# A change to a kernel

A Trainium2 kernel in Tile. Each change is traced through the code before it is run; then its result is given, and at the end why.

## The inputs

From the reference program:

~~~python
D_MODEL = 1024
BATCH = 1
SEQ = 2048
DEPTH = 1
CHUNK = 64
D_MLSTM = D_MODEL // 2
D_POOL = D_MODEL - D_MLSTM
N_HEADS = 4
HEAD_DIM = D_MLSTM // N_HEADS
CONV_WIDTH = 4
POOL_WINDOWS = (2, 4, 8, 16)
N_POOL_GROUPS = len(POOL_WINDOWS)
POOL_GROUP_DIM = D_POOL // N_POOL_GROUPS
N_EXPERT_GROUPS = 4
EXPERTS_PER_GROUP = 8
N_EXPERTS = N_EXPERT_GROUPS * EXPERTS_PER_GROUP
TOP_K = 2
D_EXPERT = D_MODEL // 2
MOE_BLOCK = 128
EPS = 1e-6
COL_U = 0
COL_V = COL_U + D_MLSTM
COL_O = COL_V + D_MLSTM
COL_I = COL_O + D_MLSTM
COL_F = COL_I + N_HEADS
COL_P = COL_F + N_HEADS
IN_COLS = COL_P + D_POOL
kernel_name = "hybrid_mlstm_pool_hmoe_block"
_drawn_inputs = setup_inputs
def setup_inputs(seed: int = 0) -> dict:
    key = jax.random.key(seed)
    ks = jax.random.split(key, 28)
    L = DEPTH
    def nrm(k, shape, scale):
        return jax.random.normal(k, shape, jnp.float32) * scale
    return {
        'x': nrm(ks[0], (BATCH, SEQ, D_MODEL), 1.0),
        'c': nrm(ks[1], (BATCH, D_MODEL), 1.0),
        'ada_w': nrm(ks[2], (L, D_MODEL, 6 * D_MODEL), D_MODEL ** -0.5),
        'ada_b': nrm(ks[3], (L, 6 * D_MODEL), 0.02),
        'norm1_g': 1.0 + nrm(ks[4], (L, D_MODEL), 0.02),
        'w_in': nrm(ks[5], (L, D_MODEL, IN_COLS), D_MODEL ** -0.5),
        'conv_w': nrm(ks[6], (L, CONV_WIDTH, D_MLSTM), CONV_WIDTH ** -0.5),
        'conv_b': nrm(ks[7], (L, D_MLSTM), 0.02),
        'w_q': nrm(ks[8], (L, N_HEADS, HEAD_DIM, HEAD_DIM), HEAD_DIM ** -0.5),
        'w_k': nrm(ks[9], (L, N_HEADS, HEAD_DIM, HEAD_DIM), HEAD_DIM ** -0.5),
        'b_igate': nrm(ks[10], (L, N_HEADS), 0.1),
        'b_fgate': jnp.linspace(3.0, 6.0, N_HEADS, dtype=jnp.float32)[None, :] + nrm(ks[11], (L, N_HEADS), 0.1),
        'mlstm_norm_g': 1.0 + nrm(ks[12], (L, D_MLSTM), 0.02),
        'mlstm_skip': 1.0 + nrm(ks[13], (L, D_MLSTM), 0.1),
        'w_pool': nrm(ks[14], (L, N_POOL_GROUPS, POOL_GROUP_DIM, POOL_GROUP_DIM), POOL_GROUP_DIM ** -0.5),
        'b_pool': nrm(ks[15], (L, D_POOL), 0.02),
        'pool_scale': 1.0 + nrm(ks[16], (L, D_POOL), 0.1),
        'w_out': nrm(ks[17], (L, D_MODEL, D_MODEL), D_MODEL ** -0.5),
        'norm2_g': 1.0 + nrm(ks[18], (L, D_MODEL), 0.02),
        'w_router_group': nrm(ks[19], (L, D_MODEL, N_EXPERT_GROUPS), D_MODEL ** -0.5),
        'b_router_group': nrm(ks[20], (L, N_EXPERT_GROUPS), 0.01),
        'w_router_expert': nrm(ks[21], (L, D_MODEL, N_EXPERTS), D_MODEL ** -0.5),
        'b_router_expert': nrm(ks[22], (L, N_EXPERTS), 0.01),
        'w_expert_gate': nrm(ks[23], (L, N_EXPERTS, D_MODEL, D_EXPERT), D_MODEL ** -0.5),
        'w_expert_up': nrm(ks[24], (L, N_EXPERTS, D_MODEL, D_EXPERT), D_MODEL ** -0.5),
        'w_expert_down': nrm(ks[25], (L, N_EXPERTS, D_EXPERT, D_MODEL), D_EXPERT ** -0.5),
        'final_g': 1.0 + nrm(ks[26], (D_MODEL,), 0.02),
    }
def setup_inputs(seed=0):
    import zlib
    import numpy as np
    out = dict(_drawn_inputs(seed))
    spreads = {}
    factors = {'b_igate': 200.0,
     'mlstm_norm_g': 3.791,
     'b_pool': 3.513,
     'b_router_group': 14.089,
     'b_router_expert': 15.047,
     'final_g': 21.64,
     'norm2_g': 2.682}
    for name, (base, spread) in spreads.items():
        noise = np.random.default_rng([zlib.crc32(name.encode()), seed]).standard_normal(out[name].shape)
        drawn = base * np.exp(spread * noise) if base else spread * noise
        out[name] = jnp.asarray(drawn.astype(out[name].dtype))
    for name, factor in factors.items():
        out[name] = (out[name] * factor).astype(out[name].dtype)
    return out
~~~

## The kernel

This version passes the check below. Parts that the changes do not touch are left out, as marked.

~~~python
from contextlib import ExitStack
import concourse.bass as bass
import concourse.tile as tile
from concourse import mybir
from concourse.bass import ds
from concourse._compat import with_exitstack
F32 = mybir.dt.float32
F32R = mybir.dt.float32r
BF16 = mybir.dt.bfloat16
I32 = mybir.dt.int32
AF = mybir.ActivationFunctionType
OP = mybir.AluOpType
AX = mybir.AxisListType
PSUM = bass.MemoryType.PSUM
DRAM = bass.MemoryType.DRAM
P = 128
T = 2048
D = 1024
DM = 512
NH = 4
DH = 128
EPS = 1e-6
NE = 32
NGR = 4
EPG = 8
DE = 512
KT = D // P
CH = 512
NT = CH // P
NC = T // CH
CAP = T
BIG = 3.0e38
COL_U, COL_V, COL_O, COL_I, COL_P = 0, 512, 1024, 1536, 1544
WINDOWS = (2, 4, 8, 16)
HALO = 15
NB = 3
def bc(ap, shape):
    return ap.to_broadcast(shape)
def row_ap(ap, n, parts=P):
    return bass.AP(tensor=ap.tensor, offset=ap.offset, ap=[[0, parts], [1, n]])
@with_exitstack
def body(ctx, tc, x, c, ada_w, ada_b, norm1_g, w_in, conv_w, conv_b, w_q, w_k, b_igate, b_fgate,
# ... lines 43 to 45 left out
    V, S, G, PE, SP = nc.vector, nc.scalar, nc.gpsimd, nc.tensor, nc.sync
    x2 = x.rearrange("b s d -> (b s) d")
    o2 = out.rearrange("b s d -> (b s) d")
    dram = ctx.enter_context(tc.tile_pool(name="dram", bufs=1, space=DRAM))
    acc = dram.tile([T, D], F32, name="acc")
    h2d = dram.tile([T, D], F32, name="h2d")
    table = dram.tile([NE * CAP, 2], F32, name="table")
    const = ctx.enter_context(tc.tile_pool(name="const", bufs=1))
    ident = const.tile([P, P], F32, name="ident")
    V.memset(ident, 1.0)
    G.affine_select(ident, ident, pattern=[[-1, P]], compare_op=OP.is_equal, fill=0.0, base=0, channel_multiplier=1)
    gfd = dram.tile([1, D], F32, name="gfd")
    mad = dram.tile([NC, 2, NH, 2, NT // 2, P], F32, name="mad")
    base_e = const.tile([P, NE], F32, name="base_e")
    G.iota(base_e, pattern=[[CAP, NE]], base=0, channel_multiplier=0, allow_small_or_imprecise_dtypes=True)
    carry = const.tile([P, NE], F32, name="carry")
    V.tensor_copy(carry, base_e)
    cnt_i = const.tile([P, NE], I32, name="cnt_i")
    def rsqrt(pool, v, shape, name):
        y = pool.tile(shape, F32, name=name)
        t = pool.tile(shape, F32, name=name + "_t")
        V.tensor_scalar(y.bitcast(I32), v.bitcast(I32), -0.5, 1597463007.0, op0=OP.mult, op1=OP.add)
        for _ in range(3):
            V.scalar_tensor_tensor(t, v, -0.5, y, op0=OP.mult, op1=OP.mult)
            V.tensor_tensor(t, t, y, op=OP.mult)
            V.scalar_tensor_tensor(y, t, 1.5, y, op0=OP.add, op1=OP.mult)
        return y
    def split(hi, lo, src, lo_eng=None):
        S.activation(hi, src, AF.Copy)
        (lo_eng or V).tensor_tensor(lo, src, hi.bitcast(F32), op=OP.subtract)
    with ExitStack() as actx:
        ca = actx.enter_context(tc.tile_pool(name="ca", bufs=1))
        wk = actx.enter_context(tc.tile_pool(name="wk", bufs=2))
        small = actx.enter_context(tc.tile_pool(name="small", bufs=2))
        ps = actx.enter_context(tc.tile_pool(name="ps", bufs=4, space=PSUM))
        def big(shape):
            return ps.tile(shape, F32, name="big", tag="big", bufs=4)
        def sm(shape):
            return ps.tile(shape, F32, name="sm", tag="sm", bufs=4)
        cc = ca.tile([P, KT], F32, name="cc")
        SP.dma_start(cc, c.rearrange("b (p j) -> p (b j)", p=P))
        n1 = ca.tile([P, KT], F32, name="n1")
        SP.dma_start(n1, norm1_g[0].rearrange("(p j) -> p j", p=P))
        ab = ca.tile([P, 2, KT], F32, name="ab")
        SP.dma_start(ab, bass.AP(tensor=ada_b.tensor, offset=ada_b.offset, ap=[[KT, P], [D, 2], [1, KT]]))
        silc = ca.tile([P, KT], F32, name="silc")
        S.activation(silc, cc, AF.Silu)
        ones = ca.tile([P, P], F32, name="ones")
        V.memset(ones, 1.0)
        A1 = ca.tile([P, KT], F32, name="A1")
        B1 = ca.tile([P, KT], F32, name="B1")
        A2 = ca.tile([P, D], F32, name="A2")
        B2 = ca.tile([P, D], F32, name="B2")
        gate_a = ca.tile([P, D], F32, name="gate_a")
        aw = ada_w[0].rearrange("(p j) n -> p j n", j=KT)
        def ada_sum(six, a):
            for j in range(KT):
                w = wk.tile([P, D], F32, name="adaw", tag="h2", bufs=2)
                SP.dma_start(w, aw[:, j, six * D:(six + 1) * D])
                s = silc[:, j:j + 1]
                if j == 0:
                    V.tensor_scalar(a, w, s, None, op0=OP.mult)
                else:
                    V.scalar_tensor_tensor(a, w, s, a, op0=OP.mult, op1=OP.add)
                yield
        def ada_col(six, dst, bias, g):
            a = wk.tile([P, D], F32, name="adaacc", tag="h2T", bufs=1)
            yield from ada_sum(six, a)
            pc = sm([P, KT])
            for j in range(KT):
                PE.matmul(pc[:, j:j + 1], a[:, j::KT], ones[:, 0:1], start=True, stop=True)
            V.tensor_tensor(dst, pc, bias, op=OP.add)
            if g is not None:
                V.scalar_tensor_tensor(dst, dst, 1.0, g, op0=OP.add, op1=OP.mult)
            yield
        def ada_row(six, dst, g):
            yield from ada_sum(six, dst)
            for hf in range(2):
                s = slice(hf * 512, hf * 512 + 512)
                b = wk.tile([P, 512], F32, name="adab", tag="xrh", bufs=2)
                SP.dma_start(b, row_ap(ada_b[0, six * D + hf * 512:six * D + hf * 512 + 512], 512))
                pr = sm([P, 512])
                PE.matmul(pr, ones, dst[:, s], start=True, stop=True)
                V.tensor_tensor(dst[:, s], pr, b, op=OP.add)
                if g is not None:
                    gr = wk.tile([P, 512], F32, name="adag", tag="x1h", bufs=3)
                    SP.dma_start(gr, row_ap(g[hf * 512:hf * 512 + 512], 512))
                    V.scalar_tensor_tensor(dst[:, s], dst[:, s], 1.0, gr, op0=OP.add, op1=OP.mult)
                yield
        def ada_rest():
            yield from ada_row(2, gate_a, None)
            yield from ada_row(4, A2, norm2_g[0])
            yield from ada_row(3, B2, None)
            gate_f = wk.tile([P, D], F32, name="gate_f", tag="h2T", bufs=1)
            yield from ada_row(5, gate_f, None)
            SP.dma_start(gfd, gate_f[0:1, :])
            yield
        xqs = {}
        def load_x(ch):
            if ch >= NC:
                return
            for t in range(NT):
                xq = wk.tile([P, D], F32, name="xq", bufs=NT)
                r = (ch * NT + t) * P
                SP.dma_start(xq, x2[r:r + P, :])
                xqs[ch, t] = xq
        load_x(0)
        for _ in ada_col(1, A1, ab[:, 1, :], n1):
            pass
        for _ in ada_col(0, B1, ab[:, 0, :], None):
            pass
        wq_s = ca.tile([P, NH, DH], F32, name="wq_s")
        wk_s = ca.tile([P, NH, DH], F32, name="wk_s")
        wp_s = ca.tile([P, NH, DH], F32, name="wp_s")
# ... lines 160 to 163 left out
        vrow = wk.tile([36, P], F32, name="vrow", tag="t2k", bufs=3)
# ... lines 165 to 169 left out
        vec = ca.tile([P, 9, 4], F32, name="vec")
        V.tensor_copy(vec.rearrange("p a b -> p (a b)"), vps)
        cw, cb, ng, sk, bp, pscl = vec[:, 0:4, :], vec[:, 4, :], vec[:, 5, :], vec[:, 6, :], vec[:, 7, :], vec[:, 8, :]
        bps = ca.tile([P, 4], F32, name="bps")
        V.tensor_tensor(bps, bp, pscl, op=OP.mult)
        bi = ca.tile([NH, 1], F32, name="bi")
        bf = ca.tile([NH, 1], F32, name="bf")
        S.dma_start(bi, b_igate.rearrange("l h -> h l"))
        S.dma_start(bf, b_fgate.rearrange("l h -> h l"))
        wif = ca.tile([P, KT, 8], F32, name="wif")
        wi = w_in[0].rearrange("(p j) n -> p j n", j=KT)
        S.dma_start(wif, wi[:, :, COL_I:COL_I + 8])
        wr = ca.tile([P, KT, 36], F32, name="wr")
        S.dma_start(wr[:, :, 0:4], w_rg[0].rearrange("(p j) n -> p j n", j=KT))
        S.dma_start(wr[:, :, 4:36], w_re[0].rearrange("(p j) n -> p j n", j=KT))
        br = ca.tile([P, 36], F32, name="br")
        S.dma_start(br[:, 0:4], row_ap(b_rg, 4))
        S.dma_start(br[:, 4:36], row_ap(b_re, 32))
        pen = ca.tile([P, P], F32, name="pen")
        V.memset(pen, 0.0)
        G.affine_select(pen, pen, pattern=[[1, P]], compare_op=OP.is_ge, fill=1.0e30, base=0, channel_multiplier=-1)
        upper = ca.tile([P, P], BF16, name="upper")
        V.memset(upper, 1.0)
        G.affine_select(upper, upper, pattern=[[1, P]], compare_op=OP.is_gt, fill=0.0, base=0, channel_multiplier=-1)
        onesb = ca.tile([P, P], BF16, name="onesb")
        V.memset(onesb, 1.0)
        one4 = ca.tile([NH, P], F32, name="one4")
        V.memset(one4, 1.0)
        i4m = ca.tile([P, NGR], F32, name="i4m")
        G.iota(i4m, pattern=[[1, NGR]], base=0, channel_multiplier=0, allow_small_or_imprecise_dtypes=True)
        i8m = ca.tile([P, EPG], F32, name="i8m")
        G.iota(i8m, pattern=[[1, EPG]], base=0, channel_multiplier=0, allow_small_or_imprecise_dtypes=True)
        iott = ca.tile([P, T // P], F32, name="iott")
        G.iota(iott, pattern=[[P, T // P]], base=0, channel_multiplier=1, allow_small_or_imprecise_dtypes=True)
        wcor = ca.tile([P, NGR, HALO + 1], F32, name="wcor")
# ... lines 205 to 208 left out
        fill = wk.tile([P, P, 2], F32, name="fill", tag="t2k", bufs=3)
# ... lines 210 to 214 left out
        u = ca.tile([P, NH, 3 + CH], F32, name="u")
        V.memset(u[:, :, 0:3], 0.0)
        uc = ca.tile([P, NH, CH], F32, name="uc")
        pt = ca.tile([P, NH, HALO + CH], F32, name="pt")
        V.memset(pt[:, :, 0:HALO], 0.0)
        so = u[:, :, 3:3 + CH]
        utail = ca.tile([P, NH, 3], F32, name="utail")
        ptail = ca.tile([P, NH, HALO], F32, name="ptail")
        v1 = ca.tile([P, NT, NH, DH + 1], F32, name="v1")
        V.memset(v1[:, :, :, DH:DH + 1], 1.0)
        C = ca.tile([P, NH, DH + 1], F32, name="C")
        V.memset(C, 0.0)
        mx = ca.tile([NH, 1 + CH // 2], F32, name="mx")
        V.memset(mx[:, 0:1], 0.0)
        hh = ca.tile([P, KT, CH], F32R, name="hh")
        hl = ca.tile([P, KT, CH], F32R, name="hl")
        HK = KT // 2
        def mm3(out_, ah, al, bh, bl, first, last):
            PE.matmul(out_, ah, bh, start=first, stop=False)
            PE.matmul(out_, ah, bl, start=False, stop=False)
            PE.matmul(out_, al, bh, start=False, stop=last)
        def unit_list(ch):
            for vh in range(2):
                for kh in range(2):
                    yield "v", vh, kh
            for kind in "upo":
                for g in range(2):
                    for kh in range(2):
                        yield kind, g, kh
            for hf in range(2):
                for kk in (2, 3, 0, 1):
                    yield "w", hf, kk
        cols_of = {"u": COL_U, "p": COL_P, "o": COL_O, "v": COL_V}
        raw_q, unit_q = [], []
        def fetch(spec):
            kind, g, kh = spec
            ks = slice(kh * HK, (kh + 1) * HK)
            if kind == "w":
                raw = wk.tile([P, 2, 512], F32, name="wraw", tag="wraw", bufs=2)
                SP.dma_start(raw, w_out[0, kh * 2 * P:(kh + 1) * 2 * P, g * 512:g * 512 + 512]
                             .rearrange("(i p) n -> p i n", p=P))
            else:
                w = 264 if (kind, g) == ("v", 0) else 256
                raw = wk.tile([P, HK, w], F32, name="wraw", tag="wraw", bufs=2)
                c0 = cols_of[kind] + g * 256
# ... lines 260 to 263 left out
        def prepare():
            raw = raw_q.pop(0)
            hi = wk.tile(list(raw.shape), F32R, name="whi", tag="whi", bufs=2)
            lo = wk.tile(list(raw.shape), F32R, name="wlo", tag="wlo", bufs=2)
            split(hi, lo, raw)
            unit_q.append((hi, lo))
        specs = [s_ for ch in range(NC) for s_ in unit_list(ch)]
        pos = [0, 0]
        def next_unit():
            while pos[0] < len(specs) and pos[0] < pos[1] + 3:
                fetch(specs[pos[0]])
                pos[0] += 1
            while raw_q and len(unit_q) < 2:
                prepare()
                if pos[0] < len(specs):
                    fetch(specs[pos[0]])
                    pos[0] += 1
            pos[1] += 1
            return unit_q.pop(0)
        STEP = 6
        class Counter:
            n = 0
        def tick(n=3):
            Counter.n += n
            if Counter.n >= STEP:
                Counter.n = 0
                return True
            return False
        def in_v(ch, vh, ifc):
            w = 264 if vh == 0 else 256
            pb = [big([P, w]) for _ in range(NT)]
            for kh in range(2):
                hi, lo = next_unit()
                for t in range(NT):
                    for k in range(HK):
                        kk = kh * HK + k
                        mm3(pb[t], hh[:, kk, t * P:(t + 1) * P], hl[:, kk, t * P:(t + 1) * P],
                            hi[:, k, :], lo[:, k, :], kk == 0, kk == KT - 1)
                        if tick(1.5):
                            yield
# ... lines 304 to 307 left out
        def in_w(evac):
            pb = [big([P, CH]) for _ in range(2)]
            for kh in range(2):
                hi, lo = next_unit()
                for b in range(2):
                    for k in range(HK):
                        kk = kh * HK + k
                        mm3(pb[b], hi[:, k, b * P:(b + 1) * P], lo[:, k, b * P:(b + 1) * P],
                            hh[:, kk, :], hl[:, kk, :], kk == 0, kk == KT - 1)
                        if tick():
# ... lines 318 to 320 left out
        def ev_u(b, p_):
            S.activation(u[:, b, 3:3 + CH], p_, AF.Copy)
        def ev_p(b, p_):
            S.activation(pt[:, b, HALO:HALO + CH], p_, AF.Copy)
        def ev_o(b, p_):
            S.activation(so[:, b, :], p_, AF.Tanh, scale=0.5)
            V.tensor_scalar(so[:, b, :], so[:, b, :], 0.5, 0.5, op0=OP.mult, op1=OP.add)
        def out_w(ch, hf, ss, need_y):
            cs = slice(hf * 512, hf * 512 + 512)
            pb = [big([P, 512]) for _ in range(NT)]
            xr = {}
            for n, kk in enumerate((2, 3, 0, 1)):
                if n == 2:
                    need_y()
                hi, lo = next_unit()
                for i in range(2):
                    k = kk * 2 + i
                    src = so[:, k, :] if k < 4 else pt[:, k - 4, HALO:HALO + CH]
                    yh = wk.tile([P, CH], F32R, name="yh", bufs=2)
                    yl = wk.tile([P, CH], F32R, name="yl", bufs=2)
                    split(yh, yl, src)
                    for t in range(NT):
                        mm3(pb[t], yh[:, t * P:(t + 1) * P], yl[:, t * P:(t + 1) * P], hi[:, i, :], lo[:, i, :],
                            n == 0 and i == 0, n == 3 and i == 1)
                        if tick():
                            yield
            for t in range(NT):
                r = (ch * NT + t) * P
                xr = wk.tile([P, 512], F32, name="xrh", bufs=2)
                SP.dma_start(xr, x2[r:r + P, cs])
                x1 = wk.tile([P, 512], F32, name="x1h", bufs=3)
                V.tensor_tensor(x1, pb[t], gate_a[:, cs], op=OP.mult)
                G.tensor_tensor(x1, x1, xr, op=OP.add)
                SP.dma_start(acc[r:r + P, cs], x1)
                junk = wk.tile([P, 512], BF16, name="junk2", bufs=1)
                S.activation(junk, x1, AF.Square, accum_out=ss[:, t, hf:hf + 1])
        def make_hT(ch):
            ss = small.tile([P, NT], F32, name="ss1")
            xs = [xqs[ch, t] for t in range(NT)]
            for t in range(NT):
                junk = wk.tile([P, D], BF16, name="junk", tag="t2k", bufs=3)
# ... lines 362 to 367 left out
            for j in range(KT):
# ... lines 369 to 371 left out
                hf = wk.tile([P, CH], F32, name="hf", tag="t2k", bufs=3)
                S.activation(hf, p_, AF.Identity, scale=A1[:, j:j + 1], bias=B1[:, j:j + 1])
                V.tensor_copy(hh[:, j, :], hf)
                V.tensor_tensor(hl[:, j, :], hf, hh[:, j, :].bitcast(F32), op=OP.subtract)
                yield
        RT = 2
        RW = RT * P
        def rows(ch, ifc, res):
            for t0 in range(0, NT, RT):
# ... lines 381 to 384 left out
                ir = small.tile([NH, RW], F32, name="ir", bufs=1)
                fr = small.tile([NH, RW], F32, name="fr", tag="fr", bufs=1)
                lf = small.tile([NH, RW], F32, name="lf", bufs=1)
                br_ = small.tile([NH, RT, P], F32, name="brow", bufs=1)
                ma = small.tile([NH, 2, RT, P], F32, name="ma", bufs=1)
# ... lines 390 to 408 left out
                ws = small.tile([NH, RT, P], F32, name="wsr", tag="fr", bufs=1)
# ... lines 410 to 421 left out
                cols = small.tile([P, RT, 3, NH], F32, name="cols", bufs=4)
# ... lines 423 to 425 left out
        def conv():
            for h in range(NH):
                V.tensor_scalar(uc[:, h, :], u[:, h, 0:CH], cw[:, 0, h:h + 1], None, op0=OP.mult)
                for j in range(1, 4):
                    V.scalar_tensor_tensor(uc[:, h, :], u[:, h, j:j + CH], cw[:, j, h:h + 1], uc[:, h, :],
                                           op0=OP.mult, op1=OP.add)
                yield
            V.tensor_copy(utail, u[:, :, CH:CH + 3])
            V.tensor_copy(u[:, :, 0:3], utail)
            for h in range(NH):
                S.activation(uc[:, h, :], uc[:, h, :], AF.Silu, bias=cb[:, h:h + 1])
            yield
        def mlstm(ch, res):
            late = None
            for t in range(NT):
                cols = res[t // RT][:, t % RT]
                tk = slice(t * P, (t + 1) * P)
                den = small.tile([P, NH], F32, name="den")
                ssq = small.tile([P, NH], F32, name="ssq")
                bcs = wk.tile([P, NH, 2, P], F32, name="bcs", bufs=2)
# ... lines 446 to 449 left out
                for hp in range(2):
# ... lines 451 to 455 left out
                    qk = wk.tile([P, 4, P], F32, name="qk", bufs=2)
                    S.activation(qk, pqk, AF.Copy)
                    qks.append(qk)
                    Dm = wk.tile([P, 2, P], F32, name="Dm", bufs=2)
# ... lines 460 to 469 left out
                for hp in range(2):
# ... lines 471 to 476 left out
                    qs = wk.tile([P, 2, P], F32, name="qs", bufs=2)
                    V.tensor_tensor(qs, qk[:, 0:2, :], bcs[:, 2 * hp:2 * hp + 2, 1, :], op=OP.mult)
                    V.tensor_tensor(Dm, Dm, psk[:, 0:2, :], op=OP.mult)
                    kw = wk.tile([P, 2, P], F32, name="kw", bufs=2)
# ... lines 481 to 485 left out
                for hp in range(2):
# ... lines 487 to 497 left out
                    nu = wk.tile([P, 2, DH + 1], F32, name="nu", bufs=2)
                    S.activation(nu, pn, AF.Copy)
                    nus.append(nu)
                    for i in range(2):
                        h = 2 * hp + i
                        jk = wk.tile([P, DH], BF16, name="jk", bufs=1)
# ... lines 504 to 509 left out
        def mlstm_end(t, cols, nus, den, ssq):
            tk = slice(t * P, (t + 1) * P)
            V.tensor_tensor(den, den, cols[:, 2, :], op=OP.max)
            V.reciprocal(den, den)
# ... lines 514 to 518 left out
            hn = wk.tile([P, NH, P], F32, name="hn", bufs=1)
# ... lines 520 to 525 left out
            zt = wk.tile([P, NH, P], F32, name="zt", tag="t2k", bufs=3)
# ... lines 527 to 531 left out
        def y_mul():
            for h in range(NH):
                (G if h % 2 else V).tensor_tensor(so[:, h, :], so[:, h, :], uc[:, h, :], op=OP.mult)
            yield
        def pool(ch):
            V.tensor_copy(ptail, pt[:, :, CH:CH + HALO])
            n = HALO + CH
            for g, w in enumerate(WINDOWS):
                s = wk.tile([P, HALO + CH], F32, name="pl0", tag="t2k2", bufs=2)
                V.tensor_tensor(s[:, 1:n], pt[:, g, 1:n], pt[:, g, 0:n - 1], op=OP.add)
                lo, step = 1, 2
                while step < w:
                    s2 = wk.tile([P, HALO + CH], F32, name="pl1", tag="t2k2", bufs=2)
                    V.tensor_tensor(s2[:, lo + step:n], s[:, lo + step:n], s[:, lo:n - step], op=OP.add)
                    lo, step, s = lo + step, step * 2, s2
                if ch == 0:
                    V.tensor_tensor(s[:, HALO:2 * HALO + 1], s[:, HALO:2 * HALO + 1], wcor[:, g, :], op=OP.mult)
                V.scalar_tensor_tensor(s[:, HALO:n], s[:, HALO:n], 1.0 / w, pt[:, g, HALO:n], op0=OP.mult,
                                       op1=OP.subtract)
                py = sm([P, CH])
                PE.matmul(py, wp_s[:, g, :], s[:, HALO:n], start=True, stop=True)
                S.activation(pt[:, g, HALO:n], py, AF.Identity, scale=pscl[:, g:g + 1], bias=bps[:, g:g + 1])
                yield
        def second(ch, ss2):
            ss = small.tile([P, NT], F32, name="ss2s")
# ... lines 557 to 560 left out
            lg = small.tile([P, NT, 36], F32, name="lg")
            for t in range(NT):
                r = (ch * NT + t) * P
                h2 = wk.tile([P, D], F32, name="h2", tag="h2", bufs=2)
# ... lines 565 to 568 left out
                h2T = wk.tile([P, KT, P], F32, name="h2T", bufs=1)
# ... lines 570 to 582 left out
        def first_max(vals, n, iota, name):
            m = small.tile([P, NT, 1], F32, name=name + "m", bufs=1)
            V.tensor_reduce(m, vals, axis=AX.X, op=OP.max)
            k = small.tile([P, NT, n], F32, name=name + "k", bufs=1)
            V.tensor_tensor(k, vals, bc(m, [P, NT, n]), op=OP.is_equal)
            V.scalar_tensor_tensor(k, k, -16.0, bc(iota[:, None, :], [P, NT, n]), op0=OP.mult, op1=OP.add)
            kmin = small.tile([P, NT, 1], F32, name=name + "n", bufs=1)
            V.tensor_reduce(kmin, k, axis=AX.X, op=OP.min)
            V.tensor_tensor(k, k, bc(kmin, [P, NT, n]), op=OP.is_equal)
            return k, m
        scats = []
        def route(ch, lg):
            ge = lg[:, :, 0:NGR]
            og, gm = first_max(ge, NGR, i4m, "g")
            eg = small.tile([P, NT, NGR], F32, name="eg", bufs=1)
            V.tensor_tensor(eg, ge, bc(gm, [P, NT, NGR]), op=OP.subtract)
            S.activation(eg, eg, AF.Exp)
            gg = small.tile([P, NT, 1], F32, name="gg", bufs=1)
# ... lines 601 to 604 left out
            se = small.tile([P, NT, NGR, EPG], F32, name="se", bufs=1)
            es = small.tile([P, NT, EPG], F32, name="es", bufs=1)
# ... lines 607 to 613 left out
            e2 = small.tile([P, NT, EPG], F32, name="e2", bufs=1)
# ... lines 615 to 617 left out
            pay = small.tile([P, NT, 2, 2], F32, name="pay")
            dl = small.tile([P, NT, 1], F32, name="dl", bufs=1)
            V.tensor_tensor(dl, m2, m1, op=OP.subtract)
            S.activation(dl, dl, AF.Exp)
            dn = small.tile([P, NT, 1], F32, name="dn", bufs=1)
# ... lines 623 to 630 left out
            oh = small.tile([P, 2, NT, NGR, EPG], F32, name="oh", bufs=1)
# ... lines 632 to 636 left out
            ob = small.tile([P, NT, NE], BF16, name="ob", bufs=1)
# ... lines 638 to 640 left out
            for t in range(NT + 1):
                for t2 in range(min(t + 1, NT)):
                    PE.matmul(pr[:, t, :], upper if t2 == t else onesb, ob[:, t2, :], start=(t2 == 0),
                              stop=(t2 == min(t, NT - 1)))
            rk = small.tile([P, NT, NE], F32, name="rk", bufs=1)
            V.tensor_tensor(rk, pr[:, 0:NT, :], bc(carry[:, None, :], [P, NT, NE]), op=OP.add)
            V.tensor_tensor(carry, pr[:, NT, :], carry, op=OP.add)
            sl = small.tile([P, 2, NT], F32, name="sl", bufs=1)
# ... lines 649 to 651 left out
            si = small.tile([P, 2, NT], I32, name="si")
# ... lines 653 to 663 left out
        def step():
            while side:
                try:
                    next(side[0])
                    return
                except StopIteration:
                    side.pop(0)
        def finish(*gens):
            while any(g in side for g in gens):
                step()
        def dense(gen, every=1):
            n = 0
            for _ in gen:
                n += 1
                if n % every == 0:
                    step()
        for _ in make_hT(0):
            pass
        ss2 = None
        for ch in range(NC):
            load_x(ch + 1)
            if ch == 0:
                side.append(ada_rest())
            else:
                side.append(second(ch - 1, ss2))
            ifc = small.tile([P, NT, 8], F32, name="ifc")
# ... lines 690 to 712 left out
            ss2 = small.tile([P, NT, 2], F32, name="ss2")
            def need_y():
                finish(ml)
                if not done:
                    for _ in y_mul():
                        pass
                    done.append(1)
            done = []
            nxt = None
            for hf in range(2):
                dense(out_w(ch, hf, ss2, need_y))
                if hf == 0 and ch + 1 < NC:
                    nxt = make_hT(ch + 1)
                    side.insert(0, nxt)
            finish(*side)
        side.append(second(NC - 1, ss2))
        finish(*side)
        V.tensor_tensor(carry, carry, base_e, op=OP.subtract)
        V.tensor_copy(cnt_i, carry)
    lst = const.tile([1, 2 * NE + 1], I32, name="llist")
    def late_blocks(lp):
        nb = lp.tile([1, NE], F32, name="lnb")
        inc = lp.tile([1, NE], F32, name="linc")
        one = lp.tile([1, NE], F32, name="lone")
        jj = lp.tile([1, NE], F32, name="ljj")
        le = lp.tile([1, NE, NE], F32, name="lle")
        ej = lp.tile([1, NE], F32, name="lej")
        bj = lp.tile([1, NE], F32, name="lbj")
        V.memset(nb, 0.0)
        V.memset(one, 1.0)
        for b in range(NB, CAP // P):
            V.scalar_tensor_tensor(nb, carry[0:1, :], float(b * P), nb, op0=OP.is_gt, op1=OP.add)
        V.tensor_tensor_scan(inc, one, nb, 0.0, op0=OP.mult, op1=OP.add)
        V.tensor_scalar(jj, base_e[0:1, :], 1.0 / CAP, None, op0=OP.mult)
        V.tensor_tensor(le, bc(inc[:, None, :], [1, NE, NE]), bc(jj[:, :, None], [1, NE, NE]), op=OP.is_le)
        V.tensor_reduce(ej, le, axis=AX.X, op=OP.add)
        V.tensor_scalar(ej, ej, float(NE - 1), None, op0=OP.min)
        V.tensor_tensor(le, le, bc(nb[:, None, :], [1, NE, NE]), op=OP.mult)
        V.tensor_reduce(bj, le, axis=AX.X, op=OP.add)
        V.tensor_tensor(bj, jj, bj, op=OP.subtract)
        V.tensor_scalar(bj, bj, float(NB), float(CAP // P - 1), op0=OP.add, op1=OP.min)
        V.tensor_copy(lst[:, 0:NE], ej)
        V.tensor_copy(lst[:, NE:2 * NE], bj)
        V.tensor_copy(lst[:, 2 * NE:2 * NE + 1], inc[:, NE - 1:NE])
    with ExitStack() as mctx:
        cm = mctx.enter_context(tc.tile_pool(name="cm", bufs=1))
        wb = mctx.enter_context(tc.tile_pool(name="wb", bufs=2))
        ps = mctx.enter_context(tc.tile_pool(name="psm", bufs=2, space=PSUM))
        cnt = [nc.values_load(cnt_i[0:1, e:e + 1], min_val=0, max_val=CAP) for e in range(NE)]
        tab = table.rearrange("(e b p) k -> b e (p k)", b=CAP // P, p=P)
        tb = cm.tile([NB * NE, 2 * P], F32, name="tb")
        for b in range(NB):
            SP.dma_start(tb[b * NE:(b + 1) * NE, :], tab[b])
        tp = ps.tile([P, 2, NB * NE], F32, name="pxt", tag="pxt", bufs=2)
        for i in range(2):
            PE.transpose(tp[:, i, :], tb[:, i::2], ident[:NB * NE, :NB * NE])
        gts = cm.tile([P, NB * NE], F32, name="gts")
        V.tensor_copy(gts, tp[:, 1, :])
        gix = cm.tile([P, NB * NE], I32, name="gix")
        six = cm.tile([P, NB * NE], I32, name="six")
        V.tensor_copy(six, tp[:, 0, :])
        lim = cm.tile([P, NB, NE], F32, name="lim")
        for b in range(NB):
            V.tensor_scalar(lim[:, b, :], carry, float(b * P) if b else -1.0, float(T + 1), op0=OP.is_le, op1=OP.mult)
        tkf = cm.tile([P, NB * NE], F32, name="tkf")
        V.scalar_tensor_tensor(tkf, lim.rearrange("p b e -> p (b e)"), float(T - 1), tp[:, 0, :], op0=OP.add,
                               op1=OP.min)
        V.tensor_copy(gix, tkf)
        gate_f = cm.tile([P, D], F32, name="gate_f")
        SP.dma_start(gate_f, bass.AP(tensor=gfd.tensor, offset=gfd.offset, ap=[[0, P], [1, D]]))
        late_blocks(cm)
        egw = w_eg[0].rearrange("e (p j) n -> e p j n", j=KT)
        euw = w_eu[0].rearrange("e (p j) n -> e p j n", j=KT)
        edw = w_ed[0].rearrange("e (s p) n -> e p s n", p=P)
        raws, units, xgs = {}, {}, {}
        order = [g * EPG + i for i in range(EPG) for g in range(NGR)]
        def load(e):
            if e >= NE:
                return
            for m, src in enumerate((egw[order[e]], euw[order[e]], edw[order[e]])):
                n = 4 if m < 2 else 2
                for h in range(2):
                    raw = wb.tile([P, n, 2048 // n], F32, name="eraw", tag="eraw", bufs=6)
                    SP.dma_start(raw, src[:, h * n:(h + 1) * n, :])
                    raws[e, m, h] = raw
        def split_w(e, m, qs=range(4)):
            if e >= NE:
                return
            n, w = (2, 512) if m < 2 else (1, 1024)
            for q in qs:
                hi = wb.tile([P, n, w], F32R, name="ehi", tag=f"ehi{m}{q}", bufs=1)
                lo = wb.tile([P, n, w], F32R, name="elo", tag=f"elo{m}{q}", bufs=1)
                split(hi, lo, raws[e, m, q // 2][:, (q % 2) * n:(q % 2 + 1) * n, :], G if q == 3 else V)
                units[e, m, q] = hi, lo
        def gather(e):
            if e >= NE:
                return
            for b in range(NB):
                q = b * NE + order[e]
                xg = wb.tile([P, D], F32, name="xg", tag="xg" if b == 0 else "xgl", bufs=2 if b == 0 else 2)
                G.indirect_dma_start(out=xg, out_offset=None, in_=h2d[:, :], bounds_check=T - 1, oob_is_err=False,
                                     in_offset=bass.IndirectOffsetOnAxis(ap=gix[:, q:q + 1], axis=0))
                xgs[e, b] = xg
        def x_t(e, b):
            xg = xgs[e, b]
            xh = wb.tile([P, KT, P], F32R, name="xh", bufs=2)
            xl = wb.tile([P, KT, P], F32R, name="xl", bufs=2)
            for q in range(2):
                p_ = ps.tile([P, 4, P], F32, name="pxt", tag="pxt", bufs=2)
                for j in range(4):
                    PE.transpose(p_[:, j, :], xg[:, q * 4 + j::KT], ident)
                s = slice(q * 4, q * 4 + 4)
                S.activation(xh[:, s, :], p_, AF.Copy)
                V.tensor_tensor(xl[:, s, :], p_, xh[:, s, :].bitcast(F32), op=OP.subtract)
            return xh, xl
        def mm3(out_, ah, al, bh, bl, first, last):
            PE.matmul(out_, ah, bh, start=first, stop=False)
            PE.matmul(out_, ah, bl, start=False, stop=False)
            PE.matmul(out_, al, bh, start=False, stop=last)
        def core(e, b, x, after=None):
            xh, xl = x
            q = b * NE + order[e]
            after = after or (lambda m: None)
            pg = ps.tile([P, DE], F32, name="pg", bufs=1)
            for k in range(KT):
                hi, lo = units[e, 0, k // 2]
                mm3(pg, xh[:, k, :], xl[:, k, :], hi[:, k % 2, :], lo[:, k % 2, :], k == 0, k == KT - 1)
            a = wb.tile([P, DE], F32, name="act", bufs=1)
            S.activation(a, pg, AF.Silu)
            after(0)
            ah = wb.tile([P, 4, P], F32R, name="ah", bufs=1)
            al = wb.tile([P, 4, P], F32R, name="al", bufs=1)
            for h in range(2):
                cs = slice(h * 256, h * 256 + 256)
                pu = ps.tile([P, 256], F32, name="pu", bufs=2)
                for k in range(KT):
                    hi, lo = units[e, 1, k // 2]
                    mm3(pu, xh[:, k, :], xl[:, k, :], hi[:, k % 2, cs], lo[:, k % 2, cs], k == 0, k == KT - 1)
                V.tensor_tensor(a[:, cs], a[:, cs], pu, op=OP.mult)
            after(1)
            py = [ps.tile([P, 512], F32, name=f"py{hf}", bufs=1) for hf in range(2)]
            for h in range(2):
                p_ = ps.tile([P, 2, P], F32, name="pat", bufs=1)
                for j in range(2):
                    PE.transpose(p_[:, j, :], a[:, (2 * h + j) * P:(2 * h + j + 1) * P], ident)
                s = slice(2 * h, 2 * h + 2)
                S.activation(ah[:, s, :], p_, AF.Copy)
                V.tensor_tensor(al[:, s, :], p_, ah[:, s, :].bitcast(F32), op=OP.subtract)
                after(2 + h)
                for k in (2 * h, 2 * h + 1):
                    hi, lo = units[e, 2, k]
                    for hf in range(2):
                        cs = slice(hf * 512, hf * 512 + 512)
                        mm3(py[hf], ah[:, k, :], al[:, k, :], hi[:, 0, cs], lo[:, 0, cs], k == 0, k == 3)
            y = wb.tile([P, D], F32, name="y", bufs=2)
            for hf in range(2):
                cs = slice(hf * 512, hf * 512 + 512)
                V.scalar_tensor_tensor(y[:, cs], py[hf], gts[:, q:q + 1], gate_f[:, cs], op0=OP.mult, op1=OP.mult)
            after(4)
            G.indirect_dma_start(out=acc[:, :], out_offset=bass.IndirectOffsetOnAxis(ap=six[:, q:q + 1], axis=0),
                                 in_=y, in_offset=None, bounds_check=T - 1, oob_is_err=False, compute_op=OP.add)
        load(0)
        for m in range(3):
            split_w(0, m)
        gather(0)
        x0 = x_t(0, 0)
        load(1)
        for e in range(NE):
            gather(e + 1)
            for b in range(NB - 1, 0, -1):
                with tc.If(cnt[order[e]] > b * P):
                    core(e, b, x_t(e, b))
            nxt = []
            def after(m, e=e, nxt=nxt):
                if m == 0:
                    split_w(e + 1, 0)
                elif m == 1:
                    if e + 1 < NE:
                        nxt.append(x_t(e + 1, 0))
                elif m in (2, 3):
                    split_w(e + 1, 1, (0, 1) if m == 2 else (2, 3))
                else:
                    split_w(e + 1, 2)
                    load(e + 2)
            core(e, 0, x0, after)
            x0 = nxt[0] if nxt else None
    n_late = nc.values_load(lst[0:1, 2 * NE:2 * NE + 1], min_val=0, max_val=NE)
    with tc.If(n_late > 0):
        with ExitStack() as lctx:
            lb = lctx.enter_context(tc.tile_pool(name="lb", bufs=1))
            lw = lctx.enter_context(tc.tile_pool(name="lw", bufs=2))
            ps = lctx.enter_context(tc.tile_pool(name="psl", bufs=1, space=PSUM))
            gate_l = lb.tile([P, D], F32, name="gate_l")
            SP.dma_start(gate_l, bass.AP(tensor=gfd.tensor, offset=gfd.offset, ap=[[0, P], [1, D]]))
            wgr = w_eg[0].rearrange("e (p j) n -> e p (j n)", j=KT)
            wur = w_eu[0].rearrange("e (p j) n -> e p (j n)", j=KT)
            wdr = w_ed[0].rearrange("e (p j) n -> e p (j n)", j=4)
            tbl = table.rearrange("(e b p) k -> (e b) p k", b=CAP // P, p=P)
            with tc.For_i(0, n_late, 1) as j:
                ev = nc.values_load(lst[0:1, ds(j, 1)], engines=(mybir.EngineType.SP,), min_val=0, max_val=NE - 1)
                bv = nc.values_load(lst[0:1, ds(j + NE, 1)], engines=(mybir.EngineType.SP,), min_val=0,
                                    max_val=CAP // P - 1)
                sl = lb.tile([P, 2], F32, name="lsl")
                SP.dma_start(sl, tbl[ds(ev * (CAP // P) + bv, 1)].rearrange("a p k -> (a p) k"))
                gi = lb.tile([P, 1], I32, name="lgi")
                si = lb.tile([P, 1], I32, name="lsi")
                tf = lb.tile([P, 1], F32, name="ltf")
                V.tensor_copy(si, sl[:, 0:1])
                V.tensor_scalar(tf, sl[:, 0:1], float(T - 1), None, op0=OP.min)
                V.tensor_copy(gi, tf)
                xg = lb.tile([P, D], F32, name="lxg")
                G.indirect_dma_start(out=xg, out_offset=None, in_=h2d[:, :],
                                     in_offset=bass.IndirectOffsetOnAxis(ap=gi[:, 0:1], axis=0))
                xh = lb.tile([P, KT, P], F32R, name="lxh")
                xl = lb.tile([P, KT, P], F32R, name="lxl")
                for q in range(2):
                    p_ = ps.tile([P, 4, P], F32, name="lpx")
                    for i in range(4):
                        PE.transpose(p_[:, i, :], xg[:, q * 4 + i::KT], ident)
                    s = slice(q * 4, q * 4 + 4)
                    S.activation(xh[:, s, :], p_, AF.Copy)
                    V.tensor_tensor(xl[:, s, :], p_, xh[:, s, :].bitcast(F32), op=OP.subtract)
                def part(src, k, n):
                    raw = lw.tile([P, 1, 512], F32, name="lraw")
                    SP.dma_start(raw, src[ds(ev, 1), :, k * 512:(k + 1) * 512].rearrange("a p n -> p a n"))
                    hi = lw.tile([P, 512], F32R, name="lhi")
                    lo = lw.tile([P, 512], F32R, name="llo")
                    split(hi, lo, raw[:, 0, :])
                    return hi, lo
                pgu = [ps.tile([P, DE], F32, name=f"lp{m}") for m in range(2)]
                for m, src in enumerate((wgr, wur)):
                    for k in range(KT):
                        hi, lo = part(src, k, 512)
                        PE.matmul(pgu[m], xh[:, k, :], hi, start=k == 0, stop=False)
                        PE.matmul(pgu[m], xh[:, k, :], lo, start=False, stop=False)
                        PE.matmul(pgu[m], xl[:, k, :], hi, start=False, stop=k == KT - 1)
                a = lb.tile([P, DE], F32, name="lact")
                S.activation(a, pgu[0], AF.Silu)
                V.tensor_tensor(a, a, pgu[1], op=OP.mult)
                p_ = ps.tile([P, 4, P], F32, name="lpx")
                for i in range(4):
                    PE.transpose(p_[:, i, :], a[:, i::4], ident)
                ah = lb.tile([P, 4, P], F32R, name="lah")
                al = lb.tile([P, 4, P], F32R, name="lal")
                S.activation(ah, p_, AF.Copy)
                V.tensor_tensor(al, p_, ah.bitcast(F32), op=OP.subtract)
                y = lb.tile([P, D], F32, name="ly")
                for hf in range(2):
                    cs = slice(hf * 512, hf * 512 + 512)
                    py = ps.tile([P, 512], F32, name="lpy")
                    for k in range(4):
                        hi, lo = part(wdr, 2 * k + hf, 512)
                        PE.matmul(py, ah[:, k, :], hi, start=k == 0, stop=False)
                        PE.matmul(py, ah[:, k, :], lo, start=False, stop=False)
                        PE.matmul(py, al[:, k, :], hi, start=False, stop=k == 3)
                    V.scalar_tensor_tensor(y[:, cs], py, sl[:, 1:2], gate_l[:, cs], op0=OP.mult, op1=OP.mult)
                G.indirect_dma_start(out=acc[:, :], out_offset=bass.IndirectOffsetOnAxis(ap=si[:, 0:1], axis=0),
                                     in_=y, in_offset=None, bounds_check=T - 1, oob_is_err=False,
                                     compute_op=OP.add)
    with ExitStack() as fctx:
        fp = fctx.enter_context(tc.tile_pool(name="fp", bufs=3))
        fg = fp.tile([P, D], F32, name="fg", bufs=1)
        S.dma_start(fg, row_ap(final_g, D))
        for t0 in range(0, T // P, 2):
            n = 2
            xt_ = fp.tile([P, n, D], F32, name="xf", bufs=4)
            SP.dma_start(xt_, acc[t0 * P:(t0 + n) * P, :].rearrange("(a p) d -> p a d", p=P))
            ss = fp.tile([P, n], F32, name="ssf")
            for i in range(n):
                jf = fp.tile([P, D], BF16, name="jf", bufs=2)
# ... lines 983 to 988 left out
_INS = ['x', 'c', 'ada_w', 'ada_b', 'norm1_g', 'w_in', 'conv_w', 'conv_b', 'w_q', 'w_k', 'b_igate', 'b_fgate',
# ... lines 990 to 992 left out
_OUTS = [((1, 2048, 1024), 'float32')]
def kernel(**inputs):
# ... lines 995 to 1001 left out
    for name in _INS:
        a = _np.ascontiguousarray(inputs[name])
        arrays[f"in_{name}_dram"] = a
        args.append(nc.dram_tensor(f"in_{name}_dram", a.shape, _mybir.dt.from_np(a.dtype), kind="ExternalInput").ap())
    for i, (shape, dtype) in enumerate(_OUTS):
        dt = _mybir.dt.from_np(_np.dtype(dtype))
        args.append(nc.dram_tensor(f"out_{i}_dram", shape, dt, kind="ExternalOutput").ap())
    with _tile.TileContext(nc) as tc:
        body(tc, *args)
    r = _run(nc, [arrays], core_ids=[0])
    return r.results[0]["out_0_dram"]
~~~

## The check

Each version is built for the chip and then run in the instruction-level simulator with its race detector on. The run must end, and the outputs must be finite and agree with the reference within bounds. A version can fail by a data race, a semaphore race, a deadlock, NaN or inf, wrong values, a read of memory that it has not written, or a refusal by the build. The simulator fills memory that was never written with NaN and refuses most reads of bytes that still belong to an earlier tile. Tile gives a tile its slot at its first write; tiles of one tag take their slots in the order in which the code first writes them, while other ready work may be reordered; a deadlock over slots is found when the kernel is built.

## Change 1, to the kernel above

~~~diff
--- before.py
+++ after.py
@@ -800,16 +800,16 @@
                 return
             n, w = (2, 512) if m < 2 else (1, 1024)
             for q in qs:
-                hi = wb.tile([P, n, w], F32R, name="ehi", tag=f"ehi{m}{q}", bufs=1)
-                lo = wb.tile([P, n, w], F32R, name="elo", tag=f"elo{m}{q}", bufs=1)
+                hi = wb.tile([P, n, w], F32R, name="ehi", tag=f"ehi{m}{q}", bufs=2 if (m, q) == (2, 3) else 1)
+                lo = wb.tile([P, n, w], F32R, name="elo", tag=f"elo{m}{q}", bufs=2 if (m, q) == (2, 3) else 1)
                 split(hi, lo, raws[e, m, q // 2][:, (q % 2) * n:(q % 2 + 1) * n, :], G if q == 3 else V)
                 units[e, m, q] = hi, lo
-        def gather(e):
+        def gather(e, bs):
             if e >= NE:
                 return
-            for b in range(NB):
+            for b in bs:
                 q = b * NE + order[e]
-                xg = wb.tile([P, D], F32, name="xg", tag="xg" if b == 0 else "xgl", bufs=2 if b == 0 else 2)
+                xg = wb.tile([P, D], F32, name="xg", tag="xg" if b == 0 else f"xg{b}", bufs=2 if b == 0 else 1)
                 G.indirect_dma_start(out=xg, out_offset=None, in_=h2d[:, :], bounds_check=T - 1, oob_is_err=False,
                                      in_offset=bass.IndirectOffsetOnAxis(ap=gix[:, q:q + 1], axis=0))
                 xgs[e, b] = xg
@@ -834,37 +834,51 @@
             q = b * NE + order[e]
             after = after or (lambda m: None)
             pg = ps.tile([P, DE], F32, name="pg", bufs=1)
-            for k in range(KT):
-                hi, lo = units[e, 0, k // 2]
-                mm3(pg, xh[:, k, :], xl[:, k, :], hi[:, k % 2, :], lo[:, k % 2, :], k == 0, k == KT - 1)
             a = wb.tile([P, DE], F32, name="act", bufs=1)
-            S.activation(a, pg, AF.Silu)
-            after(0)
             ah = wb.tile([P, 4, P], F32R, name="ah", bufs=1)
             al = wb.tile([P, 4, P], F32R, name="al", bufs=1)
-            for h in range(2):
+            pus = [ps.tile([P, 256], F32, name="pu", bufs=2) for _ in range(2)]
+            py = [ps.tile([P, 512], F32, name=f"py{hf}", bufs=1) for hf in range(2)]
+            def up(h, k0, k1):
                 cs = slice(h * 256, h * 256 + 256)
-                pu = ps.tile([P, 256], F32, name="pu", bufs=2)
-                for k in range(KT):
+                for k in range(k0, k1):
                     hi, lo = units[e, 1, k // 2]
-                    mm3(pu, xh[:, k, :], xl[:, k, :], hi[:, k % 2, cs], lo[:, k % 2, cs], k == 0, k == KT - 1)
-                V.tensor_tensor(a[:, cs], a[:, cs], pu, op=OP.mult)
-            after(1)
-            py = [ps.tile([P, 512], F32, name=f"py{hf}", bufs=1) for hf in range(2)]
-            for h in range(2):
+                    mm3(pus[h], xh[:, k, :], xl[:, k, :], hi[:, k % 2, cs], lo[:, k % 2, cs], k == 0, k == KT - 1)
+            def gated(h):
+                cs = slice(h * 256, h * 256 + 256)
+                V.tensor_tensor(a[:, cs], a[:, cs], pus[h], op=OP.mult)
+            def turn(h):
                 p_ = ps.tile([P, 2, P], F32, name="pat", bufs=1)
                 for j in range(2):
                     PE.transpose(p_[:, j, :], a[:, (2 * h + j) * P:(2 * h + j + 1) * P], ident)
                 s = slice(2 * h, 2 * h + 2)
                 S.activation(ah[:, s, :], p_, AF.Copy)
                 V.tensor_tensor(al[:, s, :], p_, ah[:, s, :].bitcast(F32), op=OP.subtract)
-                after(2 + h)
-                for k in (2 * h, 2 * h + 1):
-                    hi, lo = units[e, 2, k]
-                    for hf in range(2):
-                        cs = slice(hf * 512, hf * 512 + 512)
-                        mm3(py[hf], ah[:, k, :], al[:, k, :], hi[:, 0, cs], lo[:, 0, cs], k == 0, k == 3)
-            y = wb.tile([P, D], F32, name="y", bufs=2)
+            def down(k):
+                hi, lo = units[e, 2, k]
+                for hf in range(2):
+                    cs = slice(hf * 512, hf * 512 + 512)
+                    mm3(py[hf], ah[:, k, :], al[:, k, :], hi[:, 0, cs], lo[:, 0, cs], k == 0, k == 3)
+            for k in range(KT):
+                hi, lo = units[e, 0, k // 2]
+                mm3(pg, xh[:, k, :], xl[:, k, :], hi[:, k % 2, :], lo[:, k % 2, :], k == 0, k == KT - 1)
+            S.activation(a, pg, AF.Silu)
+            after(0)
+            up(0, 0, KT)
+            gated(0)
+            after(1)
+            up(1, 0, KT // 2)
+            turn(0)
+            up(1, KT // 2, KT)
+            gated(1)
+            after(2)
+            down(0)
+            turn(1)
+            after(3)
+            down(1)
+            down(2)
+            down(3)
+            y = wb.tile([P, D], F32, name="y", bufs=1)
             for hf in range(2):
                 cs = slice(hf * 512, hf * 512 + 512)
                 V.scalar_tensor_tensor(y[:, cs], py[hf], gts[:, q:q + 1], gate_f[:, cs], op0=OP.mult, op1=OP.mult)
@@ -874,23 +888,27 @@
         load(0)
         for m in range(3):
             split_w(0, m)
-        gather(0)
+        gather(0, range(NB))
         x0 = x_t(0, 0)
         load(1)
         for e in range(NE):
-            gather(e + 1)
-            for b in range(NB - 1, 0, -1):
-                with tc.If(cnt[order[e]] > b * P):
-                    core(e, b, x_t(e, b))
+            gather(e + 1, (0,))
+            with tc.If(cnt[order[e]] > P):
+                with tc.If(cnt[order[e]] > 2 * P):
+                    core(e, 2, x_t(e, 2))
+                core(e, 1, x_t(e, 1))
+            gather(e + 1, range(1, NB))
             nxt = []
             def after(m, e=e, nxt=nxt):
                 if m == 0:
-                    split_w(e + 1, 0)
+                    split_w(e + 1, 0, (0, 1))
                 elif m == 1:
+                    split_w(e + 1, 0, (2, 3))
+                elif m == 2:
                     if e + 1 < NE:
                         nxt.append(x_t(e + 1, 0))
-                elif m in (2, 3):
-                    split_w(e + 1, 1, (0, 1) if m == 2 else (2, 3))
+                elif m == 3:
+                    split_w(e + 1, 1)
                 else:
                     split_w(e + 1, 2)
                     load(e + 2)
~~~

### Trace

1. Hunks in order.
- `split_w`: tags `ehi23` and `elo23` go from one slot to two.
- `gather(e, bs)`: takes a block list; tag `xgl` (two slots) becomes `xg1` and `xg2`, one slot each; `xg` keeps two.
- `core`: tile() calls for `act`, `ah`, `al`, `pu` (twice), `py0`, `py1` move to the top; the up, transpose and down matmuls are interleaved; the `after` hooks move; `y` goes from two slots to one.
- Prologue: `gather(0, range(NB))`.
- Loop: `gather(e + 1, (0,))` before two nested `tc.If` blocks, `gather(e + 1, range(1, NB))` after them.
- `after`: gate splits at m = 0 and 1, `x_t(e + 1, 0)` at m = 2, up splits at m = 3, down splits and `load(e + 2)` at m = 4.

2. SBUF in `wb`, per partition. `ehi23` and `elo23` are `[P, 1, 1024]` at 4 bytes, 4096 B each; a second slot each adds 8192 B. `y` at `[P, D]` fp32 drops one slot, minus 4096 B. `xgl` 2 × 4096 against `xg1` + `xg2` is no change. Sum after the change:
- `eraw` 6 × 8192 = 49152
- `ehi`/`elo` 26 × 4096 = 106496
- `xg`, `xg1`, `xg2` 4 × 4096 = 16384
- `xh`, `xl` 2 × 2 × 4096 = 16384
- `act`, `ah`, `al` 3 × 2048 = 6144
- `y` 4096

That is 198656 B.

3. The other live pools. Pool `cm` has `bufs=1`: `tb` 1024, `gts`, `gix`, `six`, `lim`, `tkf` 5 × 384 = 1920, `gate_f` 4096, `lle` 4096, six `[1, NE]` tiles 6 × 128 = 768; 11904 B. `const`: `ident` 512, `base_e`, `carry`, `cnt_i` 384, `llist` 260 padded to about 288; 1184 B. Total 198656 + 11904 + 1184 = 211744 B. The Trainium skill, SBUF — State Buffer, gives 224 KiB active less a 16 KiB descriptor scratch, about 208 KiB = 212992 B. The margin is about 1250 B. It fits on these figures, narrowly; `y` at one slot is what pays for half of the growth.

4. PSUM in `psm`: `pxt` 2 banks, `pg` 1, `pu` 2, `py0` 1, `py1` 1, `pat` 1: 8 banks, the same tags and counts. The two `pus` tiles are live together and take the two `pu` slots, one bank each.

5. Does interleaving break an accumulation group? Order on TensorE: `up(1, 0, 4)` into `pus[1]` (start at k = 0), `turn(0)` into `pat`, `up(1, 4, 8)` into `pus[1]` with `k == 0` false. The Trainium skill, PSUM — Partial Sum Buffer, states that a first matmul clears the written-bits only of the bank holding its output. `pat` is a separate tile in its own bank, so `pus[1]` keeps its bits and k = 4..7 accumulate; `stop` falls at k = 7. Likewise `down(0)` opens `py0` and `py1`, `turn(1)` writes `pat`, `down(1..3)` add. In `core(e, 0)`, `x_t` writes `pxt` before `down(0)`, another bank again.

6. Data order on `a`, `ah`, `al`. `S.activation(a, pg, AF.Silu)` writes all 512 columns. `gated(0)` finishes columns 0:256 before `turn(0)` reads blocks 0 and 1 (columns 0:256). `gated(1)` precedes `turn(1)`, which reads 256:512. `down(0)` and `down(1)` read `ah[:, 0]`, `ah[:, 1]` from `turn(0)`; `down(2)`, `down(3)` read indices 2, 3 from `turn(1)`. Each read has its writer earlier in the code, on tracked tiles. All k are covered once.

7. Slot cycles for the weight units, one slot each but for `ehi23` and `elo23`, which have two. Unit (e+1, 0, q) is written at `after(0)` or `after(1)`; its slot is freed by the `pg` loop of `core(e, 0)`, already traced, and by the If blocks of e, earlier still. Unit (e+1, 1, q) at `after(3)` needs both `up` calls, which end before `gated(1)`. Unit (e+1, 2, q) at `after(4)` needs `down(q)` for q = 0 to 2; q = 3 has a second slot. Every writer stands after the last reader of the previous tile in the code.

8. Python names. `units[e + 1, m, q]` is a new key, so `core(e, ·)` still reads `units[e, ·]`. `raws[e + 1, ·]` come from `load(e + 1)`, called at `after(4)` of e − 1 (or the prologue for e = 0). `load(e + 2)` takes all six `eraw` slots; the readers of (e+1, 0), (e+1, 1), (e+1, 2) are the splits at m = 0, 1, 3, 4, all traced before it. At e = 31 the splits and gathers return at `e >= NE`, `nxt` stays empty.

9. `xh`/`xl`, two slots. `x0` for e holds one slot through the If blocks. `x_t(e, 2)` takes the other; `core(e, 2)` reads it inside the inner If; `x_t(e, 1)` then needs that slot inside the outer If, after the inner block ends. Its readers, the gate and up matmuls of `core(e, 2)`, lie before. `x_t(e + 1, 0)` at `after(2)` takes the slot freed at the end of the If, while `x0` is finished by `up(1, 4, 8)`. No third live tile.

10. Gather slots. e = 0: prologue writes (0,0) in `xg` slot A, (0,1) in `xg1`, (0,2) in `xg2`. `gather(1, (0,))` takes slot B. The If blocks read `xgs[0, 2]`, `xgs[0, 1]`. Then `gather(1, range(1, 3))` rewrites `xg1`, `xg2`, after those readers. e = 15: (16,0) takes the slot of (14,0), read by `x_t` in e = 13; (16,1), (16,2) follow the If of e = 15. Do these wait for ever when a branch is skipped? The readers sit inside an If scheduled as one unit, and the new write stands after it; the wait is on the block, taken or not.

11. Are unwritten gather rows read? `lim` is T + 1 where `carry <= b * P`, so `tkf = min(lim + T - 1, token)`. For a block with count above b·P, `lim` is 0 and the index is capped at T − 1, so all 128 rows land. For an inactive block padding indices may be skipped; those tiles are read only under `cnt > 2 * P` (b = 2) and `cnt > P` (b = 1), the same conditions as `lim`. For b = 0 the threshold is −1, never met. The padding value of `table` is set in lines left out.

12. The nested condition: `cnt > 2P` implies `cnt > P`, so the set of executed blocks and their order (2, 1, 0) is unchanged.

13. `y` with one slot and the scatter into `acc`. The Trainium skill, DMA: Bandwidth & Descriptors, warns that overlapping accumulating DMAs to the same bytes lose writes. Each scatter names `acc[:, :]`, a pool tile, as output, so each is a tracked write after the last; with one `y` slot the next `scalar_tensor_tensor` also waits for the previous scatter to finish reading `y`. The next writer of `y` is a whole core later, and nothing the scatter needs depends on it.

14. Engines and operands: no new instruction kind; GpSimd `split` for q = 3 reads SBUF only; `gated` has one PSUM input.

15. Weighing. No step found a fault. The riskiest new access is the rewrite of single-slot `xg1`/`xg2`, closed by `gather(e + 1, range(1, NB))` standing after the If that reads them. The remaining risks are the roughly 1.2 KiB SBUF margin and the builder's handling of nested `tc.If`. The forecast is a pass.

Verdict before the run: it passes the check (chance of passing: 70 in 100).

### Result

The version deadlocked.

~~~text
DeadlockException: Deadlock detected!
Tile xg_9156 (needed by I-9159, InstDMACopy from kernel.py::813) is waiting for a slot of tag 'xg1' of pool 'wb' (bufs=1); all of that tag's slots are held by xg_8836.
Tile xg_9160 (needed by I-9163, InstDMACopy from kernel.py::813) is waiting for a slot of tag 'xg2' of pool 'wb' (bufs=1); all of that tag's slots are held by xg_8840.
Tile xg_9854 (needed by I-9857, InstDMACopy from kernel.py::813) is waiting for a slot of tag 'xg' (without tag= or offset=, a tile's tag is its name) of pool 'wb' (bufs=2); all of that tag's slots are held by xg_8872, xg_9363.
Tile xh_8878 (needed by I-8876, BassTileConditionalBlock from kernel.py::896) is waiting for a slot of tag 'xh' (without tag= or offset=, a tile's tag is its name) of pool 'wb' (bufs=2); only 1 of that tag's slots is held (by xh_8844), but this control-flow block can't start until as many are free as its body uses.
Tile ehi_9197 (needed by I-9199, InstActivation from kernel.py::74) is waiting for a slot of tag 'ehi00' of pool 'wb' (bufs=1); all of that tag's slots are held by ehi_8784.
Tile ehi_9201 (needed by I-9203, InstActivation from kernel.py::74) is waiting for a slot of tag 'ehi01' of pool 'wb' (bufs=1); all of that tag's slots are held by ehi_8788.
Tile ehi_9230 (needed by I-9232, InstActivation from kernel.py::74) is waiting for a slot of tag 'ehi02' of pool 'wb' (bufs=1); all of that tag's slots are held by ehi_8792.
Tile ehi_9234 (needed by I-9236, InstActivation from kernel.py::74) is waiting for a slot of tag 'ehi03' of pool 'wb' (bufs=1); all of that tag's slots are held by ehi_8796.
Tile ehi_9295 (needed by I-9297, InstActivation from kernel.py::74) is waiting for a slot of tag 'ehi10' of pool 'wb' (bufs=1); all of that tag's slots are held by ehi_8800.
Tile ehi_9299 (needed by I-9301, InstActivation from kernel.py::74) is waiting for a slot of tag 'ehi11' of pool 'wb' (bufs=1); all of that tag's slots are held by ehi_8804.
[cut]
~~~

## Trying a fix

The message, which is cut, says that the conditional block from line 896, waiting for `xh_8878`, cannot start: tag `xh` has two slots, `xh_8844` holds one, and the body needs more than the one that is free. `xh_8844` is `x0`, whose last readers are in `core(0, 0, x0, after)`, behind the block. The outer `tc.If` now holds both `x_t(e, 2)` and `x_t(e, 1)`, so its demand is two, although the inner block ends first. The waits on `xg1`, `xg2`, `xg` and `ehi00` to `ehi11` follow from the stopped block. A repair must bring each block's demand down to one `xh` and one `xl`. A third slot of both would cost 8192 B against a margin near 1250 B, so the nesting line, the fault itself, has to go.

~~~diff
--- before.py
+++ after.py
@@ -894,8 +894,7 @@
         for e in range(NE):
             gather(e + 1, (0,))
-            with tc.If(cnt[order[e]] > P):
-                with tc.If(cnt[order[e]] > 2 * P):
-                    core(e, 2, x_t(e, 2))
-                core(e, 1, x_t(e, 1))
+            for b in range(NB - 1, 0, -1):
+                with tc.If(cnt[order[e]] > b * P):
+                    core(e, b, x_t(e, b))
             gather(e + 1, range(1, NB))
             nxt = []
~~~

Each sibling block writes one `xh` and one `xl`, so it can start beside `x0`; the second starts after the first has given its slot back. Block order 2, 1, 0 and the conditions stay. `pu` needs two slots per block and both are free there; `y`, `act`, `ah` and `al` need one. The split gathers, moved hooks and second `ehi23` and `elo23` slots stay. The open risk is the SBUF total, 211744 B against about 212,800 B, which outweighs any doubt about slots. Chance of passing: 86 in 100.

The patched version passed the check.

The run confirms that sibling blocks remove the deadlock and that the SBUF total fits; the patched version was not run on a chip. For the check, the patch cures the fault, giving up only the nesting, so `cnt[order[e]]` is tested twice for every expert. "A repair must bring each block's demand down" and "has to go" say too much: calling `x_t(e, 0)` after the blocks would also free the pair that `x0` holds, a place that no run tested.

## Why change 1 failed

The rule comes from the message: a conditional block starts only when as many slots of each tag are free as its body takes for the tiles that it first writes, so a slot pinned by a tile whose readers must wait for the block never comes free for it. Here the readers of `x0` write `pg` and `pu`, tags that the block writes first. Before the change each `tc.If` held one `x_t` call, which fitted beside `x0`. By the code, the two inner `xh` tiles are never needed together.

On a chip. The build stops while the instructions are being ordered, so no program exists and nothing reaches a chip.

The trace in hindsight. Step 9 went wrong: "`x_t(e, 1)` then needs that slot inside the outer If, after the inner block ends". It assumed that a block needs only its peak of live tiles and can start on one free slot, reusing it inside.

Step 12 tested the nesting only for its condition ("the set of executed blocks and their order (2, 1, 0) is unchanged"), not for slot demand. Step 15 listed "the builder's handling of nested `tc.If`" as a remaining risk without following it, and ranked `xg1`/`xg2` as riskiest. The patched version keeps those single slots.

The sums recount correctly (198656 B, 211744 B, margin about 1,200 B, 8 banks), and the patched version has the same allocations. The runs showed no second fault.

To carry over. When `tc.If` blocks are merged or nested, count for each tag the tiles first written anywhere in the outer body, capped at `bufs`, as an upper bound on the slots that the body takes. The cap is needed because the passing kernel allocates `lpx`, with `bufs=1`, three times inside one `tc.If`. Compare that bound with `bufs` minus the slots held by tiles that are written before the block and last read inside it or behind it.
